# A change to a kernel

A Trainium2 kernel in raw Bass. Each change is traced through the code before it is run; then its result is given, and at the end why.

## The inputs

From the reference program:

~~~python
D_MODEL = 1024
BATCH = 1
SEQ = 256
DEPTH = 1
HEAD_DIM = 64
DSA_GROUPS = ((128, 1), (512, 4), (2048, 16))
DSA_HEADS_PER_GROUP = 4
DSA_HEADS = DSA_HEADS_PER_GROUP * len(DSA_GROUPS)
MOBA_HEADS = 8
MOBA_BLOCK = 256
MOBA_TOPK = 3
MOBA_Q_CHUNK = 64
D_FF = ((8 * D_MODEL // 3 + 127) // 128) * 128
DSA_WIDTH = DSA_HEADS * HEAD_DIM
MOBA_WIDTH = MOBA_HEADS * HEAD_DIM
DSA_OUT = DSA_HEADS_PER_GROUP * HEAD_DIM
IN_WIDTH = 3 * DSA_WIDTH + 3 * MOBA_WIDTH + 2 * D_MODEL
EPS = 1e-6
NEG = -1e30
f32 = jnp.float32
DEPTH_2 = 2
N_Q_A = 16
N_KV_A = 2
GROUP_A = N_Q_A // N_KV_A
WINDOW = 128
BLOCK = 128
N_H_B = 16
ROT_DIM = HEAD_DIM // 4
ROPE_THETA = 500000.0
D_FF_2 = -(-8 * D_MODEL // (3 * 256)) * 256
N_MIXERS = 2
N_A = (DEPTH_2 + 1) // 2
N_B = DEPTH_2 // 2
QKV_A = (N_Q_A + 2 * N_KV_A) * HEAD_DIM
QKV_B = 3 * N_H_B * HEAD_DIM
_drawn_inputs = setup_inputs
def setup_inputs(seed=0):
    out = dict(first_inputs(seed))
    for name, value in second_inputs(seed + 1).items():
        if name != "x":
            out[name + "_2"] = value
    return out
def setup_inputs(seed=0):
    import zlib
    import numpy as np
    out = dict(_drawn_inputs(seed))
    spreads = {}
    factors = {'norm_ffn1': 5.695,
     'norm_mix': 6.612,
     'norm_ffn2': 7.26,
     'norm_final': 2.768,
     'ada_b_2': 3.764,
     'norm1_g_2': 4.204,
     'q_norm_a_2': 8.0,
     'k_norm_a_2': 8.0,
     'sinks_a_2': 32.297,
     'norm2_g_2': 6.08}
    for name, (base, spread) in spreads.items():
        noise = np.random.default_rng([zlib.crc32(name.encode()), seed]).standard_normal(out[name].shape)
        drawn = base * np.exp(spread * noise) if base else spread * noise
        out[name] = __import__('jax').numpy.asarray(drawn.astype(out[name].dtype))
    for name, factor in factors.items():
        out[name] = (out[name] * factor).astype(out[name].dtype)
    return out
~~~

## The kernel

This version passes the check below. Parts that the changes do not touch are left out, as marked.

~~~python
import itertools
from contextlib import ExitStack
import numpy as np
import concourse.bass as bass
from concourse import mybir
ACT = mybir.ActivationFunctionType
ALU = mybir.AluOpType
AX = mybir.AxisListType
F32 = mybir.dt.float32
F32R = mybir.dt.float32r
I32 = mybir.dt.int32
P = 128
D = 1024
S = 256
KT = D // P
FF = 2816
NJ = FF // P
HD = 64
# ... lines 19 to 23 left out
NW = 8
LEAD = NW - 2
FIRST = 2
TAIL = 5
# ... lines 28 to 41 left out
def spread(units, ada, start=13, end=8):
# ... lines 43 to 80 left out
COPIED_BY_ACT = (1, 3, 5, 8, 10, 12, 14)
NEXT_NORM = {0: 1, 1: 3, 2: 5}
# ... lines 83 to 90 left out
        self.sem, self.step, self.n, self.at, self.counted = sem, step, 0, {}, False
    def tick(self, *events):
        self.n += self.step
        for event in events:
            event = event if isinstance(event, tuple) else (event,)
            assert self.at.get(event, self.n) == self.n, event
            self.at[event] = self.n
        self.at[()] = self.n
        return self.sem, self.step
    def of(self, *event):
        return self.sem, self.at[event] if self.counted else self.at.get(event, 1)
# ... lines 102 to 106 left out
    def wait_ge(self, sem, value):
        if self.seen.get(id(sem), 0) < value:
            self.seen[id(sem)] = value
            self.e.wait_ge(sem, value)
# ... lines 111 to 113 left out
def program(nc: bass.Bass, io, out):
    ctx = ExitStack()
    sb = lambda name, shape, dt=F32: ctx.enter_context(nc.sbuf_tensor(name, shape, dt))
# ... lines 117 to 120 left out
    res = [sb(f"res{t}", [P, D]) for t in range(2)]
    xn = [sb(f"xn{t}", [P, D]) for t in range(2)]
    X2 = sb("x2", [P, KT, 2, S], F32R)
    XH, XL = X2[:, :, 0, :], X2[:, :, 1, :]
    HH, HL = sb("hh", [P, KT, S], F32R), sb("hl", [P, KT, S], F32R)
# ... lines 126 to 128 left out
    ident = sb("ident", [P, P])
# ... lines 130 to 133 left out
    ARENA = 7160
    arena = sb("arena", [P, ARENA + 5896])
    PS = ctx.enter_context(nc.psum_tensor("ps", [P, 8 * 512], F32))
    AR = lambda off, n: arena[:, off:off + n]
    VEC = [AR(ARENA + D * i, D) for i in range(5)]
    bank = lambda b, n=512, off=0: PS[:, 512 * b + off:512 * b + off + n]
    halves = lambda x: [x[:, 0:512], x[:, 512:1024]]
    RES, XN = [halves(res[t]) for t in range(2)], [halves(xn[t]) for t in range(2)]
# ... lines 142 to 152 left out
    rstd = [col(3) for _ in range(2)]
# ... lines 154 to 157 left out
    q_scale, k_scale = small_pair[:, 0:1], small_pair[:, 1:2]
    neg_sink = col(16)
# ... lines 160 to 181 left out
    QT = [AR(S * i, S) for i in range(KT)]
    QK = [AR(2304 + 1152 * t, 1152) for t in range(2)]
    SV = [AR(4608 + P * t, P) for t in range(2)]
# ... lines 185 to 196 stand in the diff
    ksp = [AR(4096 + 768 * i, 768) for i in range(2)]
    kat = AR(5632, 768)
    kab = [xn[i][:, 0:768] for i in range(2)]
    unseen, below = AR(6400, P), AR(6528, P)
    sh, sl = (x[:, 5:8, :].rearrange("p f c -> p (f c)") for x in (HH, HL))
# ... lines 202 to 210 left out
    def pair_width(k):
        kind, hp, t = M_PAIRS[k]
        return M_GROUPS[kind] * P * (t + 1)
# ... lines 214 to 219 stand in the diff
    raw_place = {u: i for i, u in enumerate(units)}
    n_groups = -(-len(units) // GROUP)
    mixer_at, second_at, window_at = (raw_place[u] // GROUP for u in (("tq", "v1", 0), ("tm", "gu1", 0), ("tq", "qkv2", 0)))
# ... lines 223 to 227 left out
    place = {}
    def final_rows(q, t):
        return FINAL[t] if q == 3 else XN[t]
# ... lines 231 to 241 left out
    formed = signal("formed")
    w_hi, w_lo = signal("w_hi"), signal("w_lo")
    x_hi, x_lo = signal("x_hi"), signal("x_lo")
    ada = signal("ada")
    acted = signal("acted")
    vec = signal("vec")
    pooled = signal("pooled")
    def raw(u):
        i = raw_place[u]
        g, at = i // GROUP, i % GROUP
# ... lines 252 to 261 left out
    def mm(e, o, a, b, start, stop):
        return e.matmul(o, a, b, start=start, stop=stop)
# ... lines 264 to 355 left out
    def tensor(pe):
        e = pe.e
        evicted = {b: [] for b in range(8)}
        taken = [0]
        def claim(b):
            for s in evicted[b]:
                pe.wait_ge(*s)
            evicted[b] = None
        def take(tag):
            n = taken[0]
            assert weights[n] == tag, (weights[n], tag)
            taken[0] += 1
            return n
# ... lines 369 to 402 left out
        def x_side(q):
            return lambda k, t: (XH[:, k, P * t:P * t + P], XL[:, k, P * t:P * t + P],
                                 x_hi.of("x", q, t, k // 4), x_lo.of("x", q, t, k // 4))
# ... lines 406 to 419 left out
        def transposed(src, ready, b, *event):
            claim(b)
            place[event] = b
            pe.wait_ge(*ready)
            for i in range(4):
                x = e.transpose(bank(b, P, P * i), src[:, P * i:P * i + P], ident[:])
            x.then_inc(*formed.tick(event))
        def phase(tags, side, ks, head, tail, name, turn, evictions, first=True, base=0, before_last=None, mid=None,
                  prelude=None):
# ... lines 429 to 452 left out
        def move(q, t, turn):
            for half in range(2):
                b = next(turn)
                transposed(final_rows(q, t)[half], vec.of("out", q, t, half), b, "x", q, t, half)
                evicted[b] = [x_lo.of("x", q, t, half)]
        def boundary(q, turn):
            def mid(x):
                if x == 2:
                    move(q, 0, turn)
            return mid
        def residual(q):
            return lambda t, c: vec.of("sum" if q in (1, 2, 3) else "gated", q, t, c)
# ... lines 465 to 499 left out
        def mixer(q):
# ... lines 501 to 530 left out
            def pair_values(j):
# ... lines 532 to 538 left out
                for x in range(n_v):
                    g, kt = x // (t + 1), x % (t + 1)
# ... lines 541 to 548 left out
            for k in range(len(M_PAIRS) + 2):
                if k < len(M_PAIRS):
# ... lines 551 to 555 left out
                    for g in range(M_GROUPS[kind]):
# ... lines 557 to 560 left out
                        for half in range(2):
                            at, rows = pair_scores(k, half) + w * g, slice(HD * half, HD * half + HD)
# ... lines 563 to 586 left out
            def upward(name, m):
                kt, t0 = (2, 0) if name == "a" else (4, 2)
# ... lines 589 to 597 left out
                for k in range(kt):
                    at = P * (kt * (m % per) + k)
                    pe.wait_ge(*x_hi.of("y", t0 + k))
                    pe.wait_ge(*x_lo.of("y", t0 + k))
# ... lines 602 to 604 left out
                z.then_inc(*formed.tick(("up", name, m), *([("used", n)] if m % per == per - 1 else [])))
# ... lines 606 to 610 left out
            merged_side = lambda k, t: (XH[:, k, P * t:P * t + P], XL[:, k, P * t:P * t + P],
                                        x_hi.of("merged", k), x_lo.of("merged", k))
# ... lines 613 to 622 stand in the diff
                    pe.wait_ge(*w_hi.of(n))
                    pe.wait_ge(*w_lo.of(n))
                    for kk in range(4):
                        k, cs = 4 * h + kk, slice(256 * kk, 256 * kk + 256)
                        xh, xl, hi, lo = x_side(q)(k, t)
                        pe.wait_ge(*hi)
                        mm(e, bank(b, 256), xh, WH[:, n % NW, cs], k == 0, False)
                        mm(e, bank(b, 256), xh, WL[:, n % NW, cs], False, False)
                        pe.wait_ge(*lo)
                        i = mm(e, bank(b, 256), xl, WH[:, n % NW, cs], False, k == KT - 1)
# ... lines 633 to 647 stand in the diff
                for i in range(4):
# ... lines 649 to 725 stand in the diff
                  lambda t, c: vec.of("v3", t) if c else acted.of("v3", t), before_last=lambda: move(q, 1, turn))
            y_side = lambda k, t: ((HH if k < 5 else XH)[:, k % 5, P * t:P * t + P], (HL if k < 5 else XL)[:, k % 5, P * t:P * t + P],
                                   x_hi.of("yk", k), x_lo.of("yk", k))
# ... lines 729 to 732 left out
            def outward(k, t):
                n = take(("tm", "wo_b", k)) if t else N["tm", "wo_b", k]
                for c in range(2):
                    token_major(n, y_side, k, t, c, k == 0, False, 0, *([("used", n)] if (t, c) == (0, 1) else []))
            def scores(p):
# ... lines 738 to 743 left out
                rows = [slice(HD * h, HD * h + HD) for h in range(2)]
# ... lines 745 to 760 left out
            def values(p):
                claim(4)
                pe.wait_ge(*vec.of("v3", 1))
                pe.wait_ge(*acted.of("weigh", p))
                for h in range(2):
                    mm(e, bank(4)[HD * h:HD * h + HD, 0:256], KV[0][:, P * p + HD * h:P * p + HD * h + HD],
                       kat[:, 384 * h:384 * h + 256], True, False)
                for h in range(2):
                    x = mm(e, bank(4)[HD * h:HD * h + HD, P:256], KV[1][:, P * p + HD * h:P * p + HD * h + HD],
                           kat[:, 384 * h + 256:384 * h + 384], False, True)
                x.then_inc(*formed.tick(("values", "k", p)))
                evicted[4] = [x_lo.of("yk", p)]
# ... lines 773 to 797 left out
            ks = list(range(KT - TAIL, KT))
            phase([("tm", "wo_b", k) for k in ks], y_side, ks, 0, TAIL, "wo_b", turn, residual(6), first=False,
                  mid=boundary(6, turn))
        turn = itertools.cycle([4, 5, 6, 7])
# ... lines 802 to 811 left out
    def vector(dv):
# ... lines 813 to 830 left out
        def low_to(n):
            while split[0] < len(units) and (units[split[0]][0] == "ada" or N[units[split[0]]] <= n):
                u = units[split[0]]
                if u[0] == "ada":
                    condition(u[1], u[2])
                else:
                    low_half(N[u])
                split[0] += 1
        def at(n, limit=None):
            low_to(n + LEAD - 1 if limit is None else limit)
        def x_low(q, t):
            for half in range(2):
                dv.wait_ge(*x_hi.of("x", q, t, half))
                ps = bank(place["x", q, t, half]).rearrange("p (f c) -> p f c", f=4)
                cut = lambda x: x[:, 4 * half:4 * half + 4, P * t:P * t + P]
                e.tensor_tensor(cut(XL), ps, cut(XH).bitcast(F32), ALU.subtract).then_inc(*x_lo.tick(("x", q, t, half)))
# ... lines 847 to 850 left out
                e.scalar_tensor_tensor(r, b, FACTOR[q], r, ALU.mult, ALU.add).then_inc(*vec.tick(("sum", q, t, c)))
# ... lines 852 to 859 left out
                e.tensor_tensor(RES[t][c], RES[t][c], XN[t][c], ALU.add).then_inc(*vec.tick(("sum", q, t, c)))
# ... lines 861 to 869 left out
                e.scalar_tensor_tensor(x, r, 32.0, GAIN[slot][c], ALU.mult, ALU.mult).then_inc(*vec.tick(("gained", q, t, c)))
# ... lines 871 to 912 left out
        def boundary(q, name, n):
            for c in range(2):
                residual(q, 0, c, name)
                gained(q, 0, c)
            mean_square(q, 0)
            normalised(q, 0)
            residual(q, 1, 0, name)
            x_low(q, 0)
            gained(q, 1, 0)
            residual(q, 1, 1, name)
            gained(q, 1, 1)
            mean_square(q, 1)
            normalised(q, 1, (n + 4, n + 5))
# ... lines 926 to 946 left out
                e.tensor_tensor(xn[t][:, 0:512], wide[t], bank(5 + 2 * t), ALU.mult).then_inc(*vec.tick(("rows", i, t)))
# ... lines 948 to 953 left out
                        e.tensor_tensor(cut(HL), bank(place["rows", i, t]).rearrange("p (f c) -> p f c", f=4),
                                        cut(HH).bitcast(F32), ALU.subtract).then_inc(*x_lo.tick(("h4", i, t)))
# ... lines 956 to 980 left out
                    e.tensor_tensor(BOTH, gain_sb[:, 1, :], VEC[0], ALU.mult).then_inc(*vec.tick(("both",)))
# ... lines 982 to 985 left out
        def angles():
# ... lines 987 to 1020 left out
            mid = nearest(near, 2.0 ** -9)
# ... lines 1022 to 1027 left out
            low = scaled(turns, -c0[2])
            for k, c in ((mid, c9[2]), (far, c20[2]), (turns, -c0[1]), (mid, c9[1]), (far, c20[1])):
                low = add_product(tmp(), k, c, low)
# ... lines 1031 to 1036 left out
            e.tensor_scalar(both_angles[:, 16:32], both_angles[:, 0:16], 0.5, None, ALU.mult).then_inc(*vec.tick(("angles",)))
            dv.wait_ge(*acted.of("sines"))
            square = tmp()
            step(e.tensor_tensor(square, sines[:, 16:32], sines[:, 16:32], ALU.mult))
            view = trig.rearrange("p (t x f) -> p t x f", t=2, x=2)
            step(e.tensor_scalar(view[:, :, 0, :], square.rearrange("p (t f) -> p t f", t=2), -2.0, 1.0, ALU.mult, ALU.add))
            e.tensor_copy(view[:, :, 1, :], sines[:, 0:16].rearrange("p (t f) -> p t f", t=2)).then_inc(*vec.tick(("trig",)))
# ... lines 1044 to 1052 stand in the diff
            x_low(q, 1)
            for k in range(3, KT):
                at(N["tm", "v1", k])
# ... lines 1056 to 1061 left out
            def y_low(tile_):
                dv.wait_ge(*x_hi.of("y", tile_))
                e.tensor_tensor(HL[:, tile_, :], bank(4, S), HH[:, tile_, :].bitcast(F32), ALU.subtract).then_inc(
                    *x_lo.tick(("y", tile_)))
            for k in range(len(M_PAIRS) + 2):
                if k < len(M_PAIRS):
# ... lines 1068 to 1070 left out
                    for half in range(2):
# ... lines 1072 to 1074 left out
                        else:
                            i_tab, off = 4 + h // 3, 384 * (h % 3)
# ... lines 1077 to 1109 left out
            for m in range(KT):
                for name in "ab":
# ... lines 1112 to 1115 left out
                    dv.wait_ge(*formed.of("p tiles", "m", len(M_PAIRS) - 1, 0))
                    if m > 1:
                        dv.wait_ge(*x_lo.of("merged", m - 2))
                    e.tensor_tensor(MTMP[m % 2][name == "b"], bank(place["up", name, m], S), gate_at[2 * m + (name == "b")],
                                    ALU.mult).then_inc(*vec.tick(("up", name, m)))
                if m:
                    merge_low(m - 1)
            merge_low(KT - 1)
# ... lines 1124 to 1131 stand in the diff
                e.tensor_reduce(ss[:, cols], heads(squares), axis=AX.X, op=ALU.add).then_inc(*vec.tick(("head sum", t, h0)))
                dv.wait_ge(*vec.of("head sum", t, h0))
                e.tensor_scalar(ss[:, cols], ss[:, cols], float(HD * EPS), None, ALU.add).then_inc(*vec.tick(("head ss", t, h0)))
            def turned_heads(t, h0, n, src, with_turn):
                cols = slice(18 * t + h0, 18 * t + h0 + n)
                dst = heads(QK[t][:, HD * h0:HD * (h0 + n)])
                dv.wait_ge(*pooled.of("head power", t, h0))
                e.tensor_tensor(dst, heads(src), rs[:, cols].unsqueeze(2).to_broadcast([P, n, HD]), ALU.mult).then_inc(
# ... lines 1140 to 1145 left out
                dv.wait_ge(*vec.of("head", t, h0))
                for i, x in enumerate((x1, x2, x2, x1)):
                    p = e.tensor_tensor(parts[i], x, TURN[t][:, i, h0:h0 + n, :], ALU.mult)
                p.then_inc(*vec.tick(("turning", t, h0)))
                dv.wait_ge(*vec.of("turning", t, h0))
# ... lines 1151 to 1172 stand in the diff
                    dv.wait_ge(*formed.of("scores", "w", i))
                    dv.wait_ge(*window_in.of())
                    dv.wait_ge(*pooled.of("sinks"))
                    if i > 3:
                        dv.wait_ge(*formed.of("p tiles", "w", i - 4))
# ... lines 1178 to 1222 stand in the diff
        def stick(q):
            n = N["tm", "v3", 0]
            low_to(n + TAIL - 1)
            x_low(q, 1)
# ... lines 1227 to 1231 left out
            def masked(p):
                dv.wait_ge(*formed.of("scores", "k", p))
                dv.wait_ge(*pooled.of("unseen"))
                v = score_pair(p).rearrange("p h (b c) -> p h b c", b=4)[:, :, 0:3:2, :]
                e.tensor_tensor(v, v, unseen.unsqueeze(1).unsqueeze(1).to_broadcast([P, 2, 2, P]), ALU.add).then_inc(
# ... lines 1237 to 1246 left out
            def y_low(m):
                lo, hi = ((HL, HH) if m < 5 else (XL, XH))
                dv.wait_ge(*x_hi.of("yk", m))
                e.tensor_tensor(lo[:, m % 5, :], bank(4, 256), hi[:, m % 5, :].bitcast(F32), ALU.subtract).then_inc(
                    *x_lo.tick(("yk", m)))
# ... lines 1252 to 1291 left out
        for t in range(2):
            for c in range(2):
# ... lines 1294 to 1296 left out
                for where in range(0, 512, cols):
                    cut = lambda x: x[:, where:where + cols]
# ... lines 1299 to 1303 left out
    def scalar(ac):
        e = ac.e
        done = [0]
        def high_to(n):
            while done[0] <= min(n, len(weights) - 1):
                m = done[0]
                src, there = raw(weights[m])
                ac.wait_ge(*there)
                if m >= NW:
                    ac.wait_ge(*formed.of("used", m - NW))
                e.activation(WH[:, m % NW, :], src, ACT.Copy).then_inc(*w_hi.tick(m))
                done[0] += 1
        def at(n, limit=None):
            high_to(n + LEAD if limit is None else limit)
        def x_high(q, t):
            for half in range(2):
                ac.wait_ge(*formed.of("x", q, t, half))
                e.activation(XH[:, 4 * half:4 * half + 4, P * t:P * t + P],
                             bank(place["x", q, t, half]).rearrange("p (f c) -> p f c", f=4), ACT.Copy).then_inc(
                    *x_hi.tick(("x", q, t, half)))
# ... lines 1324 to 1337 left out
        def boundary(q, n):
            square(q, 0, 0)
            square(q, 0, 1)
            x_high(q, 0)
            square(q, 1, 0)
            high_to(n + 4)
            square(q, 1, 1)
            high_to(n + 5)
# ... lines 1346 to 1399 left out
        def mixer(q):
# ... lines 1401 to 1413 left out
            def projection(name, m):
                at(N["fm", name, m])
                ac.wait_ge(*formed.of("fm", name, m))
                if name[0] == "g":
                    i = 2 * m + (name == "gb")
                    ac.wait_ge(*(formed.of("scores", "m", 3) if i < 12 else formed.of("values", "m", 3)))
                    dst, factor = gate_at[i], 1.0
                else:
                    dst, factor = tile[name, m], -0.125 if name[0] == "q" else 1.0
# ... lines 1423 to 1426 left out
            def y_high(tile_, j):
                ac.wait_ge(*formed.of("values", "m", j))
                e.activation(HH[:, tile_, :], bank(4, S), ACT.Copy).then_inc(*x_hi.tick(("y", tile_)))
# ... lines 1430 to 1464 left out
            def merge_high(m):
                ac.wait_ge(*pooled.of("up sum", m))
                e.activation(XH[:, m, :], MTMP[m % 2][0], ACT.Copy).then_inc(*x_hi.tick(("merged", m)))
# ... lines 1468 to 1479 left out
            merge_high(KT - 1)
            n = ending([("tm", "w_out", k) for k in range(KT)], TAIL)
# ... lines 1482 to 1530 stand in the diff
                    for h in range(2):
                        stat, d = 16 * t + 2 * m + h, SSC[i % 4][:, w * h:w * h + w]
                        ac.wait_ge(*vec.of("low", "w", i, h))
# ... lines 1534 to 1562 stand in the diff
        def stick(q):
            n = N["tm", "v3", 0]
            ac.wait_ge(*pooled.of("below"))
            e.activation(tri[:], below, ACT.Copy).then_inc(*acted.tick(("tri",)))
# ... lines 1567 to 1570 left out
            for t in range(2):
                ac.wait_ge(*formed.of("v3", t, 0))
                e.activation(KV[t][:, 0:512], bank(2 * t), ACT.Copy).then_inc(*acted.tick(("v3", t)))
            e.preload_act_table_set("natural_log_exp_and_others")
            def projection(name, m):
# ... lines 1576 to 1579 left out
                e.activation(kqk[m % 4][name == "k3"], bank(place["fm", name, m], S), ACT.Copy,
                             scale=0.125 if name == "q3" else 1.0).then_inc(*acted.tick((name, m)))
# ... lines 1582 to 1600 left out
            def y_high(m):
                hi = HH if m < 5 else XH
                ac.wait_ge(*formed.of("values", "k", m))
                e.activation(hi[:, m % 5, :], bank(4, 256), ACT.Copy).then_inc(*x_hi.tick(("yk", m)))
# ... lines 1605 to 1638 left out
    def gpsimd(po):
        e = po.e
        def power(q, t):
# ... lines 1642 to 1652 left out
                e.tensor_tensor(rstd[t][:, 0:1], msq[t], mhalf[:, 0:1], ALU.pow).then_inc(*pooled.tick(("power", q, t)))
# ... lines 1654 to 1657 left out
            e.tensor_tensor(RES[t][0], RES[t][0], XN[t][0], ALU.add).then_inc(*pooled.tick(("sum", q, t, 0)))
# ... lines 1659 to 1678 left out
        e.tensor_scalar(neg_sink, neg_sink, -1.0, None, ALU.mult).then_inc(*pooled.tick(("sinks",)))
        po.wait_ge(*vec.of("trig"))
# ... lines 1681 to 1687 left out
        for t in range(2):
            for c in range(2):
                po.wait_ge(*vec.of("sum", 3, t, c))
                po.wait_ge(*acted.of("final gain"))
# ... lines 1692 to 1699 stand in the diff
            e.tensor_tensor(rs[:, cols], ss[:, cols], mhalf[:, 0:n], ALU.pow).then_inc(*pooled.tick(("head power", t, h0)))
        def turned_heads(h0):
            dst = heads(QK[1][:, HD * h0:HD * (h0 + 8)])
            x1, x2 = dst[:, :, 0:8], dst[:, :, 8:16]
            parts = [t_[:, 0:64].rearrange("p (h f) -> p h f", f=8) for t_ in turn_tmp]
            po.wait_ge(*vec.of("turned", 0, 8))
            po.wait_ge(*vec.of("head", 1, h0))
            if h0:
                po.wait_ge(*pooled.of("turned", 1, 0))
# ... lines 1709 to 1711 left out
            po.wait_ge(*pooled.of("turning", h0))
            e.tensor_tensor(x1, parts[0], parts[1], ALU.subtract)
            e.tensor_tensor(x2, parts[2], parts[3], ALU.add).then_inc(*pooled.tick(("turned", 1, h0)))
        head_power(0, 16, 2)
        head_power(1, 16, 2)
# ... lines 1717 to 1724 stand in the diff
                gated_sum(q, t)
                power(q, t)
        e.memset(unseen, 0.0).then_inc(*pooled.tick(("unseen zero",)))
        po.wait_ge(*pooled.of("unseen zero"))
# ... lines 1729 to 1731 left out
        po.wait_ge(*pooled.of("below one"))
# ... lines 1733 to 1761 left out
def lay_out(inputs):
    a = {k: np.asarray(v) for k, v in inputs.items()}
    w_in = a["w_in"][0]
    heads = [i + 8 * b for i in range(8) for b in range(2)]
# ... lines 1766 to 1843 left out
~~~

## The check

Each version is built for the chip and then run in the instruction-level simulator with its race detector on. The run must end, and the outputs must be finite and agree with the reference within bounds. A version can fail by a data race, a semaphore race, a deadlock, NaN or inf, wrong values, a read of memory that it has not written, or a refusal by the build. The simulator fills memory that was never written with NaN and refuses most reads of bytes that still belong to an earlier tile.

## Change 1, to the kernel above

~~~diff
--- before.py
+++ after.py
@@ -185,12 +185,11 @@
     TURN = [AR(ROT + 576 * t, 576).rearrange("p (i h f) -> p i h f", i=4, h=18) for t in range(2)]
     turn_tmp = [AR(6016 + 64 * i, 64) for i in range(4)]
     mask = AR(6272, S)
-    KB = AR(6528, 2 * S)
-    keys = KB.rearrange("p (h c) -> p h c", h=2)
+    keys = AR(6528, S)
     SSC = halves(VEC[0]) + halves(VEC[1])
     SPT = XN[0] + halves(QK[0][:, 0:1024])
     neg_w, total_w, inverse_w, extra_w = (stats[:, 32 * i:32 * i + 32] for i in range(4))
-    y_at = {(0, 0): XN[1][0], (0, 1): XN[1][1], (1, 0): QK[1][:, 0:512], (1, 1): QK[1][:, 512:1024]}
+    spread_out = AR(ARENA + 5 * D, 512)
     heads = lambda x: x.rearrange("p (h d) -> p h d", d=HD)
     KV = [AR(D * t, D) for t in range(2)]
     kqk = [[AR(2048 + 512 * i + 256 * j, 256) for j in range(2)] for i in range(4)]
@@ -214,6 +213,9 @@
     def pair_head(k, g, half):
         kind, hp, t = M_PAIRS[k]
         return 4 * g + 2 * hp + half
+    def window_scores(i, h):
+        return bank(4 + h, P * (i // 8 + 1))
+    Y_BANK = (7, 2, 3, 7)
     units = unit_list()
     weights = [u for u in units if u[0] != "ada"]
     N = {u: n for n, u in enumerate(weights)}
@@ -613,10 +615,11 @@
             phase([("tm", "w_out", k) for k in range(KT)], merged_side, list(range(KT)), 0, TAIL, "w_out", turn, residual(2),
                   mid=boundary(2, turn))
         def sliding(q):
-            turn = itertools.cycle([4, 5, 6, 7])
-            pair = []
+            pair = [take(("tq", "qkv2", i)) for i in range(2)]
+            for k in range(KT):
+                take(("tm", "qkv2", k))
             def quarter(t):
-                b = next(turn)
+                b = 4 + t
                 claim(b)
                 place["quarter", q, t] = b
                 for h, n in enumerate(pair):
@@ -633,15 +636,29 @@
                     if h or t:
                         i.then_inc(*formed.tick(*([("quarter", q, t)] if h else []), *([("used", n)] if t else [])))
                 evicted[b] = [acted.of("kv", t), vec.of("head", t, 16)]
-            def turn_k(t):
-                b = next(turn)
+            def queries(k, t, c):
+                n = N["tm", "qkv2", k]
+                events = ([("qkv2", t, c)] if k == KT - 1 else []) + ([("used", n)] if (t, c) == (1, 1) else [])
+                token_major(n, x_side(q), k, t, c, k == 0, k == KT - 1, 0, *events)
+                if k == KT - 1:
+                    evicted[2 * t + c] = [vec.of("head", t, 8 * c)]
+            y_side = lambda k, t: (HH[:, k, P * t:P * t + P], HL[:, k, P * t:P * t + P],
+                                   x_hi.of("yw", t, k // 4), x_lo.of("yw", t, k // 4))
+            def outward(k, t, c):
+                n = N["tm", "wo_a", k]
+                events = ([("wo_a", t, c)] if k == KT - 1 else []) + ([("used", n)] if (t, c) == (1, 1) else [])
+                token_major(n, y_side, k, t, c, k == 0, k == KT - 1, 0, *events)
+                if k == KT - 1:
+                    evicted[2 * t + c] = [residual(4)(t, c)]
+            def turn_k():
+                b = 7
                 claim(b)
-                place["turn k", t] = b
-                pe.wait_ge(*vec.of("turned", t, 16))
-                e.transpose(bank(b, P), QK[t][:, 1024:1152], ident[:]).then_inc(*formed.tick(("turn k", t)))
-                evicted[b] = [acted.of("k", t, 1)]
-            def turn_q(t, c):
-                b = next(turn)
+                for t in range(2):
+                    pe.wait_ge(*vec.of("turned", t, 16))
+                    z = e.transpose(bank(b, P, P * t), QK[t][:, 1024:1152], ident[:])
+                z.then_inc(*formed.tick(("turn k",)))
+                evicted[b] = [acted.of("k")]
+            def turn_q(t, c, b):
                 claim(b)
                 place["turn q", t, c] = b
                 pe.wait_ge(*(pooled if t else vec).of("turned", t, 8 * c))
@@ -649,77 +666,91 @@
                     z = e.transpose(bank(b, P, P * i), QK[t][:, 512 * c + P * i:512 * c + P * i + P], ident[:])
                 z.then_inc(*formed.tick(("turn q", t, c)))
                 evicted[b] = [acted.of("q", t, c)]
-            def y_turn(t, x, b=None):
-                b = next(turn) if b is None else b
-                transposed(y_at[t, x], vec.of("y", "w", t, x), b, "y turn", t, x)
-                evicted[b] = [x_lo.of("yw", t, x)]
-            def attention(i):
-                nonlocal turn
+            def scores(i):
+                t, m = i // 8, i % 8
+                pe.wait_ge(*acted.of("q", t, m // 4))
+                pe.wait_ge(*acted.of("k"))
+                claim(4)
+                claim(5)
+                for h in range(2):
+                    rows = slice(HD * h, HD * h + HD)
+                    z = mm(e, window_scores(i, h), QT[m][rows, P * t:P * t + P], keys[rows, 0:P * (t + 1)], True, True)
+                z.then_inc(*formed.tick(("scores", "w", i)))
+                evicted[4] = evicted[5] = [vec.of("low", "w", i, 1)]
+            def p_tiles(i):
+                claim(6)
+                pe.wait_ge(*acted.of("p", "w", i, 1))
+                for y in range(0, 2 * P * (i // 8 + 1), P):
+                    z = e.transpose(bank(6, P, y), SSC[i % 4][:, y:y + P], ident[:])
+                z.then_inc(*formed.tick(("p tiles", "w", i)))
+                evicted[6] = [(acted if i in COPIED_BY_ACT else vec).of("pt", "w", i)]
+            def values(i):
+                t, m = i // 8, i % 8
+                b = Y_BANK[i // 4]
+                if m % 4 == 0:
+                    claim(b)
+                pe.wait_ge(*(acted if i in COPIED_BY_ACT else vec).of("pt", "w", i))
+                for kt in range(t + 1):
+                    for h in range(2):
+                        at = P * ((t + 1) * h + kt)
+                        z = mm(e, bank(b, P, P * (m % 4))[HD * h:HD * h + HD, :], SV[kt][:, HD * h:HD * h + HD],
+                               SPT[i % 4][:, at:at + P], kt == 0, kt == t)
+                z.then_inc(*formed.tick(("values", "w", i)))
+                evicted[b] = [vec.of("y", "w", i // 4)]
+            def spread_sums(g, b):
+                claim(b)
+                place["spread", g] = b
+                pe.wait_ge(*vec.of("inverse", "w", g))
+                for j in range(4):
+                    z = e.transpose(bank(b, P, P * j), spread_out[:, P * j:P * j + P], ident[:])
+                z.then_inc(*formed.tick(("spread", g)))
+                evicted[b] = [acted.of("spread", g)]
+            quarter(0)
+            for k in range(4):
+                for c in range(2):
+                    queries(k, 0, c)
+            for half in range(2):
+                transposed(final_rows(q, 1)[half], vec.of("out", q, 1, half), 6 + half, "x", q, 1, half)
+                evicted[6 + half] = [x_lo.of("x", q, 1, half)]
+            quarter(1)
+            for ks in ((4, 5), (6, 7)):
+                for c in range(2):
+                    for k in ks:
+                        queries(k, 0, c)
+            for k in range(4):
+                for c in range(2):
+                    queries(k, 1, c)
+            turn_k()
+            turn_q(0, 0, 6)
+            for k in range(KT):
+                take(("tm", "wo_a", k))
+            for i in range(19):
                 if i < 16:
-                    t, m = i // 8, i % 8
-                    w = P * (t + 1)
-                    if i == 2:
-                        turn_q(0, 1)
-                    if i == 8:
-                        turn = itertools.cycle([2, 3])
-                    claim(i % 2)
-                    pe.wait_ge(*acted.of("q", t, m // 4))
-                    pe.wait_ge(*acted.of("k", 1, 1))
-                    mm(e, bank(i % 2, 2 * w), QT[m][:, P * t:P * t + P], KB if t else keys[:, :, 0:P], True, True).then_inc(
-                        *formed.tick(("scores", "w", i)))
-                    evicted[i % 2] = [vec.of("low", "w", i, 1)]
-                if i == 7:
-                    turn_q(1, 0)
-                    turn_q(1, 1)
-                if i == 9:
-                    y_turn(0, 0, 4)
-                if i == 13:
-                    y_turn(0, 1, 5)
-                if i == 16:
-                    y_turn(1, 0, 4)
-                j = i - 2
-                if 0 <= j < 16:
-                    t, m = j // 8, j % 8
-                    b = next(turn)
-                    claim(b)
-                    place["p tiles", "w", j] = b
-                    pe.wait_ge(*acted.of("p", "w", j, 1))
-                    for y in range(0, 2 * P * (t + 1), P):
-                        z = e.transpose(bank(b, P, y), SSC[j % 4][:, y:y + P], ident[:])
-                    z.then_inc(*formed.tick(("p tiles", "w", j)))
-                    evicted[b] = [(acted if j in COPIED_BY_ACT else vec).of("pt", "w", j)]
-                j = i - 3
-                if 0 <= j < 16:
-                    t, m = j // 8, j % 8
-                    pe.wait_ge(*(acted if j in COPIED_BY_ACT else vec).of("pt", "w", j))
-                    b, at = 4 + 2 * t + m // 4, HD * (2 * m % 8)
-                    if m % 4 == 0:
-                        claim(b)
-                    for x in range(2 * (t + 1)):
-                        h, kt = x // (t + 1), x % (t + 1)
-                        z = mm(e, bank(b, HD, at + HD * h), SPT[j % 4][:, P * x:P * x + P], SV[kt][:, HD * h:HD * h + HD],
-                               kt == 0, kt == t)
-                    z.then_inc(*formed.tick(("values", "w", j)))
-                    if m % 4 == 3:
-                        evicted[b] = [vec.of("y", "w", t, m // 4)]
-            def middle(x):
-                if x == 0:
-                    turn_k(0)
-                    turn_k(1)
-                    turn_q(0, 0)
-                if x in (2, 4):
-                    attention(x // 2 - 1)
-            pair += [take(("tq", "qkv2", i)) for i in range(2)]
-            phase([("tm", "qkv2", k) for k in range(KT)], x_side(q), list(range(KT)), 3, 5, "qkv2", turn,
-                  lambda t, c: vec.of("head", t, 8 * c), before_last=lambda: move(q, 1, turn), mid=middle, prelude=quarter)
-            turn = itertools.cycle([6, 7])
-            for i in range(2, 19):
-                attention(i)
-            turn = itertools.cycle([4, 5, 6, 7])
-            y_side = lambda k, t: (HH[:, k, P * t:P * t + P], HL[:, k, P * t:P * t + P],
-                                   x_hi.of("yw", t, k // 4), x_lo.of("yw", t, k // 4))
-            phase([("tm", "wo_a", k) for k in range(KT)], y_side, list(range(KT)), KT - TAIL, TAIL, "wo_a", turn, residual(4),
-                  before_last=lambda: y_turn(1, 1), mid=boundary(4, turn))
+                    scores(i)
+                if i in (2, 7, 11):
+                    turn_q(*{2: (0, 1, 7), 7: (1, 0, 0), 11: (1, 1, 7)}[i])
+                if 2 <= i < 18:
+                    p_tiles(i - 2)
+                if i in (6, 10, 14, 18):
+                    spread_sums(i // 4 - 1, {6: 1, 10: 7, 14: 2, 18: 6}[i])
+                if i > 2:
+                    values(i - 3)
+                if i < 8:
+                    queries(4 + i % 4, 1, i // 4)
+                elif i < 12:
+                    for k in (2 * (i % 2), 2 * (i % 2) + 1):
+                        outward(k, 0, (i - 8) // 2)
+                elif i < 16:
+                    outward(i - 8, 0, 0)
+                else:
+                    for k in {16: (4, 5), 17: (6,), 18: (7,)}[i]:
+                        outward(k, 0, 1)
+            for ks in (range(4), range(4, KT)):
+                for c in range(2):
+                    for k in ks:
+                        if (k, c) == (6, 1):
+                            move(4, 0, itertools.cycle([4, 5]))
+                        outward(k, 1, c)
         def stick(q):
             turn = itertools.cycle([4, 5, 6, 7])
             phase([("tm", "v3", k) for k in range(KT)], x_side(q), list(range(KT)), TAIL, 0, "v3", turn,
@@ -1044,9 +1075,6 @@
         def inverse_of(total, inverse, *event):
             e.reciprocal(inverse, total).then_inc(*vec.tick(event))
             dv.wait_ge(*vec.of(*event))
-        def weighted(b, off, n, dst, inverse, *event):
-            e.tensor_tensor(dst.rearrange("p (h d) -> p h d", h=n), bank(b, n * HD, off).rearrange("p (h d) -> p h d", h=n),
-                            inverse.unsqueeze(2).to_broadcast([P, n, HD]), ALU.mult).then_inc(*vec.tick(event))
         def mixer(q):
             n = N["tq", "v1", 0]
             at(n + 1)
@@ -1124,8 +1152,7 @@
             n = ending([("tm", "w_out", k) for k in range(KT)], TAIL)
             boundary(2, "w_out", n)
         def sliding(q):
-            at(N["tq", "qkv2", 1])
-            x_low(q, 1)
+            n = N["tq", "qkv2", 0]
             def scales(t, h0, n, squares):
                 cols = slice(18 * t + h0, 18 * t + h0 + n)
                 dv.wait_ge(*acted.of("head square", t, h0))
@@ -1151,22 +1178,33 @@
                 e.tensor_tensor(x1, parts[0], parts[1], ALU.subtract)
                 e.tensor_tensor(x2, parts[2], parts[3], ALU.add).then_inc(*vec.tick(("turned", t, h0)))
                 dv.wait_ge(*vec.of("turned", t, h0))
-            for t in range(2):
+            def keys_turned(t):
                 scales(t, 16, 2, QK[t][:, 1024:1152])
                 turned_heads(t, 16, 2, bank(place["quarter", 3, t], P), True)
-            n = N["tm", "qkv2", KT - 1]
-            at(n, n - TAIL + NW)
+            low_to(n + 6)
+            x_low(q, 1)
+            low_to(n + 7)
+            keys_turned(0)
+            low_to(n + 9)
+            keys_turned(1)
             scales(0, 0, 8, XN[0][0])
             scales(0, 8, 8, XN[0][1])
             turned_heads(0, 0, 8, bank(0), True)
-            scales(1, 0, 8, XN[1][0])
             turned_heads(0, 8, 8, bank(1), True)
-            def y_low(t, x):
+            n = N["tm", "wo_a", 0]
+            def y_low(g):
+                t, x = g // 2, g % 2
                 dv.wait_ge(*x_hi.of("yw", t, x))
                 cut = lambda z: z[:, 4 * x:4 * x + 4, P * t:P * t + P]
-                e.tensor_tensor(cut(HL), bank(place["y turn", t, x]).rearrange("p (f c) -> p f c", f=4), cut(HH).bitcast(F32),
+                e.tensor_tensor(cut(HL), spread_out.rearrange("p (f c) -> p f c", f=4), cut(HH).bitcast(F32),
                                 ALU.subtract).then_inc(*x_lo.tick(("yw", t, x)))
+            def weighted(g):
+                dv.wait_ge(*formed.of("values", "w", 4 * g + 3))
+                dv.wait_ge(*acted.of("spread", g))
+                e.tensor_tensor(spread_out, spread_out, bank(Y_BANK[g]), ALU.mult).then_inc(*vec.tick(("y", "w", g)))
             for i in range(19):
+                if i in (7, 11, 15):
+                    weighted(i // 4 - 1)
                 if i < 16:
                     t, m = i // 8, i % 8
                     w = P * (t + 1)
@@ -1178,45 +1216,43 @@
                     for h in range(2):
                         stat = 16 * t + 2 * m + h
                         e.tensor_tensor_reduce(
-                            out=SSC[i % 4][:, w * h:w * h + w], in0=bank(i % 2, w, w * h), in1=mask if t else mask[:, P:2 * P],
+                            out=SSC[i % 4][:, w * h:w * h + w], in0=window_scores(i, h), in1=mask if t else mask[:, P:2 * P],
                             scale=1.0, scalar=neg_sink[:, 2 * m + h:2 * m + h + 1], op0=ALU.add, op1=ALU.min,
                             accum_out=neg_w[:, stat:stat + 1]).then_inc(*vec.tick(("low", "w", i, h)))
                 if i - 1 in (3, 7, 11, 15):
-                    t, x = (i - 1) // 8, (i - 1) % 8 // 4
-                    c = slice(16 * t + 8 * x, 16 * t + 8 * x + 8)
+                    c = slice(8 * (i // 4 - 1), 8 * (i // 4 - 1) + 8)
                     dv.wait_ge(*vec.of("low", "w", i - 1, 1))
-                    e.tensor_tensor(extra_w[:, c], neg_w[:, c], neg_sink[:, 8 * x:8 * x + 8], ALU.subtract).then_inc(
-                        *vec.tick(("sink", t, x)))
-                if i in (10, 14, 17):
-                    y_low(*{10: (0, 0), 14: (0, 1), 17: (1, 0)}[i])
-                if i == 3:
-                    scales(1, 8, 8, XN[1][1])
-                if i == 4:
-                    turned_heads(1, 0, 8, bank(2), False)
-                if i == 5:
-                    turned_heads(1, 8, 8, bank(3), False)
-                if i in (8, 10, 12):
-                    low_to(n + i // 2)
+                    e.tensor_tensor(extra_w[:, c], neg_w[:, c], neg_sink[:, c.start % 16:c.start % 16 + 8], ALU.subtract).then_inc(
+                        *vec.tick(("sink", i // 4 - 1)))
                 j = i - 2
                 if 0 <= j < 16 and j not in COPIED_BY_ACT:
                     dv.wait_ge(*formed.of("p tiles", "w", j))
-                    dv.wait_ge(*(formed.of("values", "w", j - 4) if j > 3 else formed.of("qkv2", 1, 1)))
+                    if j > 3:
+                        dv.wait_ge(*formed.of("values", "w", j - 4))
                     w = 2 * P * (j // 8 + 1)
-                    e.tensor_copy(SPT[j % 4][:, 0:w], bank(place["p tiles", "w", j], w)).then_inc(*vec.tick(("pt", "w", j)))
-                j = i - 3
-                if j in (3, 7, 11, 15):
-                    t, x = j // 8, j % 8 // 4
-                    c = slice(16 * t + 8 * x, 16 * t + 8 * x + 8)
-                    dv.wait_ge(*formed.of("values", "w", j))
-                    dv.wait_ge(*acted.of("sink", t, x))
-                    e.tensor_tensor(total_w[:, c], total_w[:, c], extra_w[:, c], ALU.add).then_inc(*vec.tick(("total", t, x)))
-                    dv.wait_ge(*vec.of("total", t, x))
-                    inverse_of(total_w[:, c], inverse_w[:, c], "inverse", "w", t, x)
-                    dv.wait_ge(*formed.of("turn q", 1, 1))
-                    weighted(4 + 2 * t + x, 0, 8, y_at[t, x], inverse_w[:, c], "y", "w", t, x)
-            n = N["tm", "wo_a", 0]
-            at(n + 2, n + 2)
-            y_low(1, 1)
+                    e.tensor_copy(SPT[j % 4][:, 0:w], bank(6, w)).then_inc(*vec.tick(("pt", "w", j)))
+                if i in (5, 9, 13, 17):
+                    g = i // 4 - 1
+                    c = slice(8 * g, 8 * g + 8)
+                    dv.wait_ge(*acted.of("sink", g))
+                    dv.wait_ge(*acted.of("p", "w", 4 * g + 3, 1))
+                    e.tensor_tensor(total_w[:, c], total_w[:, c], extra_w[:, c], ALU.add).then_inc(*vec.tick(("total", g)))
+                    dv.wait_ge(*vec.of("total", g))
+                    inverse_of(total_w[:, c], inverse_w[:, c], "inverse sum", "w", g)
+                    if g:
+                        dv.wait_ge(*x_lo.of("yw", (g - 1) // 2, (g - 1) % 2))
+                    e.tensor_copy(heads(spread_out), inverse_w[:, c].unsqueeze(2).to_broadcast([P, 8, HD])).then_inc(
+                        *vec.tick(("inverse", "w", g)))
+                if i in (7, 11, 15):
+                    y_low(i // 4 - 1)
+                if i in (4, 8):
+                    scales(1, 2 * i - 8, 8, XN[1][i // 4 - 1])
+                if i in (5, 9):
+                    turned_heads(1, 2 * i - 10, 8, bank(2 + i // 8), False)
+                if i in (1, 2, 3, 6, 8, 10, 11, 12):
+                    low_to(n + (1, 2, 3, 6, 8, 10, 11, 12).index(i))
+            weighted(3)
+            y_low(3)
             n = N["tm", "wo_a", KT - 1]
             at(n, n - TAIL + NW)
             boundary(4, "wo_a", n)
@@ -1482,49 +1518,47 @@
             boundary(2, n)
         def sliding(q):
             n = N["tq", "qkv2", 0]
-            high_to(n + 1 + LEAD)
+            high_to(n + 7)
             def square_q(t, c):
                 ac.wait_ge(*formed.of("qkv2", t, c))
+                ac.wait_ge(*acted.of("res", t, c))
                 e.activation(XN[t][c], bank(2 * t + c), ACT.Square).then_inc(*acted.tick(("head square", t, 8 * c)))
-            for t in range(2):
-                if t:
-                    x_high(q, 1)
-                    for z in range(2):
-                        for c in range(2):
-                            ac.wait_ge(*pooled.of("power", 3, z))
-                            ac.wait_ge(*vec.of("gained", 3, z, c))
-                            e.activation(RES[z][c], XN[z][c], ACT.Copy, scale=rstd[z][:, 0:1]).then_inc(*acted.tick(("res", z, c)))
+            def keys_values(t):
                 ac.wait_ge(*formed.of("quarter", q, t))
                 b = place["quarter", q, t]
                 e.activation(SV[t], bank(b, P, P), ACT.Copy).then_inc(*acted.tick(("kv", t)))
                 e.activation(QK[t][:, 1024:1152], bank(b, P), ACT.Square).then_inc(*acted.tick(("head square", t, 16)))
+            keys_values(0)
+            x_high(q, 1)
+            keys_values(1)
             e.preload_act_table_set("natural_log_exp_and_others")
-            n = N["tm", "qkv2", KT - 1]
-            high_to(n - TAIL + NW)
+            high_to(n + 9)
+            for t in range(2):
+                for c in range(2):
+                    ac.wait_ge(*pooled.of("power", 3, t))
+                    ac.wait_ge(*vec.of("gained", 3, t, c))
+                    e.activation(RES[t][c], XN[t][c], ACT.Copy, scale=rstd[t][:, 0:1]).then_inc(*acted.tick(("res", t, c)))
             square_q(0, 0)
             square_q(0, 1)
-            square_q(1, 0)
-            ac.wait_ge(*pooled.of("zero keys"))
-            for t in range(2):
-                for h in range(2):
-                    rows = slice(HD * h, HD * h + HD)
-                    ac.wait_ge(*formed.of("turn k", t))
-                    e.activation(keys[rows, h, P * t:P * t + P], bank(place["turn k", t], P)[rows, :], ACT.Copy,
-                                 scale=k_scale[rows, :]).then_inc(*acted.tick(("k", t, h)))
+            n = N["tm", "wo_a", 0]
+            high_to(n + 1)
+            ac.wait_ge(*formed.of("turn k"))
+            e.activation(keys, bank(7, S), ACT.Copy, scale=k_scale).then_inc(*acted.tick(("k",)))
             def q_turned(t, c):
                 ac.wait_ge(*formed.of("turn q", t, c))
                 e.activation(AR(4 * S * c, 4 * S).rearrange("p (f c) -> p f c", f=4)[:, :, P * t:P * t + P],
                              bank(place["turn q", t, c]).rearrange("p (f c) -> p f c", f=4), ACT.Copy, scale=q_scale).then_inc(
                     *acted.tick(("q", t, c)))
-            def y_high(t, x):
-                ac.wait_ge(*formed.of("y turn", t, x))
-                e.activation(HH[:, 4 * x:4 * x + 4, P * t:P * t + P],
-                             bank(place["y turn", t, x]).rearrange("p (f c) -> p f c", f=4), ACT.Copy).then_inc(
-                    *x_hi.tick(("yw", t, x)))
+            def y_high(g):
+                t, x = g // 2, g % 2
+                ac.wait_ge(*vec.of("y", "w", g))
+                e.activation(HH[:, 4 * x:4 * x + 4, P * t:P * t + P], spread_out.rearrange("p (f c) -> p f c", f=4),
+                             ACT.Copy).then_inc(*x_hi.tick(("yw", t, x)))
+            def sums_spread(g):
+                ac.wait_ge(*formed.of("spread", g))
+                e.activation(spread_out, bank(place["spread", g]), ACT.Copy).then_inc(*acted.tick(("spread", g)))
             q_turned(0, 0)
-            for i in range(17):
-                if i == 2:
-                    q_turned(0, 1)
+            for i in range(19):
                 if i < 16:
                     t, m = i // 8, i % 8
                     w = P * (t + 1)
@@ -1534,29 +1568,27 @@
                         e.activation(d, d, ACT.Exp, bias=neg_w[:, stat:stat + 1], scale=-1.0,
                                      accum_out=total_w[:, stat:stat + 1]).then_inc(*acted.tick(("p", "w", i, h)))
                 if i - 1 in (3, 7, 11, 15):
-                    t, x = (i - 1) // 8, (i - 1) % 8 // 4
-                    c = slice(16 * t + 8 * x, 16 * t + 8 * x + 8)
-                    ac.wait_ge(*vec.of("sink", t, x))
-                    e.activation(extra_w[:, c], extra_w[:, c], ACT.Exp).then_inc(*acted.tick(("sink", t, x)))
-                if i == 0:
-                    high_to(n + 4)
-                if i == 2:
-                    square_q(1, 1)
-                if i == 7:
-                    q_turned(1, 0)
-                    q_turned(1, 1)
-                if i in (8, 10, 12):
-                    high_to(n + 1 + i // 2)
-                if i in (9, 13, 16):
-                    y_high(*{9: (0, 0), 13: (0, 1), 16: (1, 0)}[i])
+                    c = slice(8 * (i // 4 - 1), 8 * (i // 4 - 1) + 8)
+                    ac.wait_ge(*vec.of("sink", i // 4 - 1))
+                    e.activation(extra_w[:, c], extra_w[:, c], ACT.Exp).then_inc(*acted.tick(("sink", i // 4 - 1)))
+                if i in (2, 7, 11):
+                    q_turned(*{2: (0, 1), 7: (1, 0), 11: (1, 1)}[i])
                 j = i - 2
                 if j in COPIED_BY_ACT:
                     w = 2 * P * (j // 8 + 1)
                     ac.wait_ge(*formed.of("p tiles", "w", j))
-                    ac.wait_ge(*(formed.of("values", "w", j - 4) if j > 3 else formed.of("qkv2", 1, 1)))
-                    e.activation(SPT[j % 4][:, 0:w], bank(place["p tiles", "w", j], w), ACT.Copy).then_inc(
-                        *acted.tick(("pt", "w", j)))
-            y_high(1, 1)
+                    if j > 3:
+                        ac.wait_ge(*formed.of("values", "w", j - 4))
+                    e.activation(SPT[j % 4][:, 0:w], bank(6, w), ACT.Copy).then_inc(*acted.tick(("pt", "w", j)))
+                if i in (6, 10, 14, 18):
+                    sums_spread(i // 4 - 1)
+                if i in (7, 11, 15):
+                    y_high(i // 4 - 1)
+                if i in (4, 8):
+                    square_q(1, i // 4 - 1)
+                if i in (0, 1, 6, 8, 9, 10):
+                    high_to(n + 2 + (0, 1, 6, 8, 9, 10).index(i))
+            y_high(3)
             n = N["tm", "wo_a", KT - 1]
             at(n, n - TAIL + NW)
             boundary(4, n)
@@ -1692,8 +1724,6 @@
                 po.wait_ge(*formed.of("rows", 1, t))
                 e.tensor_tensor(XN[t][c], RES[t][c], GAIN[1][c], ALU.mult).then_inc(*pooled.tick(("product", t, c)))
             power(3, t)
-        po.wait_ge(*formed.of("d1", 1, 1))
-        e.memset(KB, 0.0).then_inc(*pooled.tick(("zero keys",)))
         def head_power(t, h0, n):
             cols = slice(18 * t + h0, 18 * t + h0 + n)
             po.wait_ge(*vec.of("head ss", t, h0))
@@ -1717,8 +1747,8 @@
         head_power(0, 0, 8)
         head_power(0, 8, 8)
         head_power(1, 0, 8)
+        turned_heads(0)
         head_power(1, 8, 8)
-        turned_heads(0)
         turned_heads(8)
         for q in (4, 5):
             for t in range(2):
~~~

### Trace

1. Hunks, in order.
- `keys` shrinks to `AR(6528, S)`, with no zero padding; `y_at` goes; `spread_out = AR(ARENA + 5 * D, 512)` is new.
- `window_scores(i, h)` is bank 4+h; `Y_BANK = (7, 2, 3, 7)`.
- TensorE `sliding`: fixed banks, with quarter in 4+t, `turn_k` in 7, scores in 4 and 5, p tiles in 6, values in `Y_BANK`, `spread_sums` in 1, 7, 2, 6; `queries` and `outward` replace two `phase` calls.
- VectorE: old `weighted` removed; new `weighted`, `y_low` and a broadcast copy, all on `spread_out`; `low_to` moved; the wait on `formed.of("qkv2", 1, 1)` before the first `pt` copies dropped.
- ScalarE: `res` copies moved, one `keys` copy, `sums_spread`, `y_high` from `spread_out`; the same wait dropped.
- GpSimd: `KB` memset and its `d1` wait removed; `turned_heads(0)` moved before `head_power(1, 8, 8)`.

2. Space and first writers. `spread_out` spans columns 7160+5120 = 12280 to 12792 of 13056, inside the arena. Lines left out may name the tail of the arena too; they are not printed. `keys` is written whole from `bank(7, S)` after both transposes of `turn_k`, and `scores` waits `acted.of("k")`, so the memset is not needed. The score matmuls use row tiles 0:64 and 64:128 and go to different banks, 4 and 5.

3. Do two live results share a bank?
- Bank 7: x half 1, `turn_k`, `turn_q(0,1)` at i=2, values group 0 (claimed at i=3, released by `y w 0`), spread 1 at i=10, `turn_q(1,1)` at i=11, values group 3 at i=15. `evicted[7]` is set before each claim.
- Bank 2: queries (1,0) finish at i=3 and leave `head(1,0)`; values(4) claims at i=7; spread 2 claims at i=14 on `y w 1`; `outward(0,1,0)` follows the loop.
- Bank 3: queries (1,1) finish at i=7; values(8) claims at i=11 on `head(1,8)`.
- Bank 0: `turn_q(1,0,0)` at i=7, `outward(0,0,0)` at i=8. Bank 1: spread 0 at i=6, `outward(0,0,1)` at i=10. Both rest on a claim inside `token_major`, whose lines are left out.
- In `values`, t=1 opens two groups in one bank, on partitions 0:64 and 64:128. The Trainium skill, "PSUM — Partial Sum Buffer", states that groups in different quadrants of a bank are independent, so `kt == 0` of h=1 clears nothing of h=0.
No collision appears in the printed lines.

4. The `spread_out` chain for group g: VectorE copy (tick `inverse w g`), TensorE transposes (wait it, tick `spread g`), ScalarE overwrite (waits `formed spread g`), `weighted` (waits `acted spread g` and values 4g+3), `y_high` (waits `y w g`), `y_low` (waits `x_hi yw`), next copy (waits `x_lo yw` of g-1). For g=0: i=5, 6, 6, 7, 7, 7, then 9. For g=3: 17, 18, 18, after the loop. Layout: columns 128j..128j+128 hold the inverses of statistics 2j and 2j+1, 64 columns each; transposed, they lie on partitions 0:64 and 64:128, matching `bank(b, P, P * (m % 4))[HD * h:...]`. Every link carries its semaphore.

5. Can the loop deadlock? At TensorE i=7: `scores(7)` claims on `low 6`; `turn_q(1,0,0)` needs `pooled turned(1,0)`, which needs `vec head(1,0)` from VectorE i=5, which needs `head power(1,0)`, `scales` at i=4 and `square_q(1,0)` at ScalarE i=4. All lie earlier. At i=11, `turn_q(1,1,7)` needs `acted spread 1` (ScalarE i=10) and `turned(1,8)` from `head(1,8)` at VectorE i=9. The GpSimd reorder matters: `head_power(1, 8, 8)` needs `scales` at VectorE i=8, after `scores(8)`, after `turn_q(1,0)`; `turned_heads(0)` now precedes it. `scores(12)` needs `q(1,1)` from ScalarE i=11, after `turn_q` at TensorE i=11. No cycle here.

6. Weight slots. With n0 the index of `("tq","qkv2",0)`, `tm qkv2` k is n0+2+k and `wo_a` k is n0+10+k; `high_to(m)` waits `used` of m-8.
- `high_to(n + 9)` needs `used` n0, n0+1 from `quarter(1)`, which needs `x_high(q, 1)`, issued before it.
- The later `high_to(n + 1)` converts `wo_a` 0 and 1 and waits `used` of `tm qkv2` 0 and 1, ticked in `queries(k, 1, 1)` before `turn_k`; those use weights up to n0+5 only.
- In the loop ScalarE converts `wo_a` 2, 3, 4, 5, 6, 7 at i=0, 1, 6, 8, 9, 10, waiting `used` of qkv2 2, 3 (before the loop), 4 (TensorE i=4), 5, 6, 7 (i=5, 6, 7). TensorE first needs `wo_a` 4 at i=12; VectorE reaches n+7 at i=12, needed at i=15. The counts agree.

7. The dropped wait on the first four `pt` copies. `SPT = XN[0] + halves(QK[0][:, 0:1024])`.
- `SPT[0]`, `SPT[1]` are `XN[0]`, last read by `scales(0, ...)`. Its reduce is waited on by VectorE, and `p tiles 0` follows `turn_q(0,0)`, which waits `turned(0,0)`, ticked after both `scales`. Ordered.
- `SPT[2]` is read by `turn_q(0,0)` before the loop; `SPT[3]` by `turn_q(0,1)` at i=2. The writer of j=3 waits `p tiles 3` (TensorE i=5), a later tick of `formed` than `turn q 0 1`. Ordered.

8. The moved `res` copies. ScalarE reads `XN[t][c]` after `gained 3`, and `square_q` now waits `acted res` before overwriting `XN`. `final_rows(3, 1)` is `FINAL[1]`, whose definition is left out. `square_q(0,c)` follows `qkv2(0,c)`, which TensorE forms after the transposes of tile 1, and `square_q(1,c)` later still.

9. `SSC` in `VEC[0]`, `VEC[1]`: the first `low` follows `scores(0)`, after every x transpose on TensorE. `HH` in `y_high(0)`: written after `y w 0`, which follows values(3); `queries` read only `XH`/`XL`. For g=2, `y_high` writes columns 128:256 while `outward(k,0,c)` reads 0:128, disjoint bytes.

10. `total_w` and statistics. The new wait on `acted p(4g+3, 1)` replaces the one on values; it covers all eight accumulations of group g. `c.start % 16` gives 0, 8, 0, 8, as before.

11. New operands. `weighted` has one PSUM input; `sums_spread` and the `keys` copy read PSUM on ScalarE; bank 7 is read by ScalarE alone before the next claim. After the loop `move(4, 0, ...)` waits `out 4 0`, which VectorE forms in `boundary` after `y_low(3)` and `low_to(n+3)` past `wo_a` 7. That needs `used` of `wo_a` 0..2, ticked in `outward(k,1,1)` for k<4, before `move` at (6,1). ScalarE's matching `at` needs the same. No cycle.

12. Weighing. No race, cycle or unwritten read shows in the printed lines. The riskiest new access is the in-place reuse of `spread_out`, closed by `dv.wait_ge(*x_lo.of("yw", (g - 1) // 2, (g - 1) % 2))` and `ac.wait_ge(*formed.of("spread", g))`. The claims in `token_major` and the arena tail are unseen. The forecast is a pass.

Verdict before the run: it passes the check (chance of passing: 66 in 100).

### Result

The version passed the check. It also gave the right result on a Trainium2 chip.

## Why change 1 passed

A near version failed with a data race:

~~~text
PsumBankConflict: PSUM bank conflict (core 0): DVE READ(ps) and the earlier PE WRITE(ps) both use PSUM bank 4, partitions 0-31, and nothing orders them: the earlier instruction is PE instruction #3497 and engine DVE is only synchronized with PE instructions through #3493.
Prior Instruction I-5057 :  PE Matmult out=[dt.float32@ps_set+2048:[[4096, 128], [1, 128]]] in=[dt.float32@arena_set+6528:[[13056, 64], [1, 128]], dt.float32@arena_set+512:[[13056, 64], [1, 128]]] start_tensor_calc=True stop_tensor_calc=True tile_size=(64, 128) tile_position=(0, 0) 
[cut]
~~~

From that version to this one:

~~~diff
--- before.py
+++ after.py
@@ -215,5 +215,5 @@
         return 4 * g + 2 * hp + half
     def window_scores(i, h):
-        return bank(4 + h, P * (i // 8 + 1), 256 * (i % 2))
+        return bank(4 + h, P * (i // 8 + 1))
     Y_BANK = (7, 2, 3, 7)
     units = unit_list()
@@ -671,9 +671,6 @@
                 pe.wait_ge(*acted.of("q", t, m // 4))
                 pe.wait_ge(*acted.of("k"))
-                if i > 1:
-                    pe.wait_ge(*vec.of("low", "w", i - 2, 1))
-                else:
-                    claim(4)
-                    claim(5)
+                claim(4)
+                claim(5)
                 for h in range(2):
                     rows = slice(HD * h, HD * h + HD)
~~~

The most fragile place is the pair of score banks, 4 and 5, which TensorE writes and VectorE reads on every trip. The Trainium skill, "PSUM — Partial Sum Buffer", states the deciding rule: two engines on one bank and quadrant collide even at different addresses, so the guard must be per bank and quadrant, not per address. The message reports the same kind of conflict.

Here `scores` runs `claim(4)` and `claim(5)` on every trip, and `evicted[4] = evicted[5] = [vec.of("low", "w", i, 1)]` makes `scores(i)` wait for the reads of trip i-1.

The near version alternated columns with `256 * (i % 2)` and waited only for `vec.of("low", "w", i - 2, 1)`. That protects the bytes but not the bank.

I-5057 writes `ps_set+2048` (4 × 512, the start of bank 4), 128 columns wide, from `arena_set+6528` (`keys`) and `arena_set+512` (`QT[2]`). This is `scores(2)` with h=0. The reader is not printed. It is likely the `tensor_tensor_reduce` of trip 1, reading columns 256:384 of bank 4 after waiting only for `formed.of("scores", "w", 1)`; `scores(2)` in turn waited only for trip 0. The near version on a chip: not run.

The trace in hindsight. The pass was forecast correctly, but no step tested the place where the near version broke. Step 3 lists banks 7, 2, 3, 0 and 1 and skips 4, 5 and 6. The deciding line appears only in step 5, "`scores(7)` claims on `low 6`", checked there for deadlock. Step 12 ranked `spread_out` as riskiest.

Left-out lines carried step 2 (arena tail), step 3 (claims in `token_major`), step 8 (`FINAL[1]`) and step 11 (waits in `low_half`). The removed `d1` wait was listed but not traced. The passing check and the right result on the chip settle these for this run.

To carry over. When a change assigns fixed PSUM banks to a loop in which TensorE writes and VectorE or ScalarE reads, check for every bank that each write waits for the last read anywhere in that bank and quadrant. Alternating columns inside one bank gives no second buffer.
